# A change to a kernel

A Trainium2 kernel in Tile. Each change is traced through the code before it is run; then its result is given, and at the end why.

## The inputs

From the reference program:

~~~python
D_MODEL = 1024
BATCH = 1
SEQ = 256
DEPTH = 1
CHUNK = 64
CONV_DIM = D_MODEL
CONV_WIDTH = 31
GLA_HEADS = 4
GLA_DK = D_MODEL // 2
GLA_DV = D_MODEL
GLA_HK = GLA_DK // GLA_HEADS
GLA_HV = GLA_DV // GLA_HEADS
GATE_RANK = 16
GATE_TAU = 16.0
N_GROUPS = 8
EXPERTS_PER_GROUP = 8
N_EXPERTS = N_GROUPS * EXPERTS_PER_GROUP
TOP_K = 2
D_EXPERT = D_MODEL // 2
MOE_BLOCK = 128
LN_EPS = 1e-5
RMS_EPS = 1e-6
DEEPNORM_ALPHA = (2.0 * DEPTH) ** 0.25
DEEPNORM_BETA = (8.0 * DEPTH) ** -0.25
IN_SPLITS = (CONV_DIM, CONV_DIM, GLA_DK, GLA_DK, GLA_DV, GLA_DV, GATE_RANK, D_MODEL, D_MODEL)
D_IN_PROJ = sum(IN_SPLITS)
PLE_DIM = 256
EPS = 1e-6
LRU_WIDTH = 1024
LRU_BLOCKS = 8
LRU_BLOCK = LRU_WIDTH // LRU_BLOCKS
LRU_CONV = 4
LRU_C = 8.0
N_HEADS = 8
HEAD_DIM = 128
N_KV_HEADS = 2
GROUP = N_HEADS // N_KV_HEADS
ATTN_WIDTH = N_HEADS * HEAD_DIM
KV_WIDTH = N_KV_HEADS * HEAD_DIM
IDX_HEADS = 8
IDX_DIM = 64
TOPK_MAX = 256
Q_BLOCK = 128
N_BUCKETS = 32
MAX_DISTANCE = 128
D_FF = 3072
def setup_inputs(seed=0):
    out = dict(first_inputs(seed))
    for name, value in second_inputs(seed + 1).items():
        if name != "x":
            out[name + "_2"] = value
    return out
def setup_inputs(seed=0):
    import zlib
    import numpy as np
    out = dict(_drawn_inputs(seed))
    spreads = {}
    factors = {'b_in': 3.885,
     'conv_b': 3.681,
     'conv_ln_g': 2.86,
     'conv_ln_b': 5.34,
     'b_conv_out': 4.132,
     'b_gate_up': 3.554,
     'gla_norm_g': 3.708,
     'b_router_group': 6.873,
     'b_router_expert': 7.423,
     'lru_conv_b_2': 4.165,
     'lru_ba_2': 64.0,
     'lru_bx_2': 43.147,
     'q_norm_2': 8.0,
     'k_norm_2': 8.0,
     'ffn_conv_b_2': 8.0,
     'ple_norm_2': 7.568}
    for name, (base, spread) in spreads.items():
        noise = np.random.default_rng([zlib.crc32(name.encode()), seed]).standard_normal(out[name].shape)
        drawn = base * np.exp(spread * noise) if base else spread * noise
        out[name] = __import__('jax').numpy.asarray(drawn.astype(out[name].dtype))
    for name, factor in factors.items():
        out[name] = (out[name] * factor).astype(out[name].dtype)
    return out
~~~

## The kernel

This version passes the check below. Parts that the changes do not touch are left out, as marked.

~~~python
import math
from contextlib import ExitStack
import numpy as np
import concourse.bass as bass
import concourse.tile as tile
from concourse import mybir
F32 = mybir.dt.float32
F32R = mybir.dt.float32r
I32 = mybir.dt.int32
U32 = mybir.dt.uint32
AF = mybir.ActivationFunctionType
ALU = mybir.AluOpType
AX = mybir.AxisListType
PSUM = bass.MemoryType.PSUM
T = 256
D = 1024
P = 128
KC = D // P
NT = T // P
# ... lines 20 to 23 left out
N_EXP = 64
CAP = 32
# ... lines 26 to 52 left out
NVEC = _pack(VEC, [
# ... lines 54 to 56 left out
    ("q_norm", 1), ("k_norm", 1), ("fconv_w", 72), ("fconv_b", 24), ("ln1_b", 8), ("ln1_g", 8), ("mix_norm", 8),
])
NROW = _pack(ROW, [
    ("b_k", 512), ("b_v", 1024), ("b_out", 1024),
    ("ln1_g", 1024), ("ln1_b", 1024), ("ln2_g", 1024), ("ln2_b", 1024),
    ("ffn_norm", 1024), ("ple_norm", 1024), ("b_rt", 72),
])
NCON = _pack(CON, [("ident", 128), ("sl", 128), ("su", 128), ("cind", 2), ("iota", 64), ("causal", 128), ("buck", 384)])
# ... lines 65 to 69 left out
def consts():
# ... lines 71 to 75 left out
    put("ident", np.eye(P))
# ... lines 77 to 88 left out
def layout(inp):
# ... lines 90 to 92 left out
    out["x"] = np.ascontiguousarray(x.reshape(NT, P, D).transpose(1, 0, 2)).reshape(P, NT * D)
# ... lines 94 to 114 left out
    wm = np.empty((N_EXP, 6, P, 2, 1024), np.float32)
    wm[:, 0:4, :, :, 0:512] = g["w1"][0].reshape(N_EXP, 4, 2, P, 512).transpose(0, 1, 3, 2, 4)
    wm[:, 0:4, :, :, 512:1024] = g["w3"][0].reshape(N_EXP, 4, 2, P, 512).transpose(0, 1, 3, 2, 4)
    wm[:, 4:6] = g["w2"][0].reshape(N_EXP, 4, P, 2, 512).transpose(0, 3, 2, 1, 4).reshape(N_EXP, 2, P, 2, 1024)
    out["wm"] = wm.reshape(N_EXP, 6, P, 2048)
    w2 = g["w_in_2"][0]
    lx, lg, qq, kk, vv, qi, ki, wi, ga, gb = np.split(w2, np.cumsum([1024, 1024, 1024, 256, 256, 512, 64, 8, 1024])[:9], axis=1)
# ... lines 122 to 128 left out
    out["w2"] = np.concatenate(parts, 0)
    w = np.concatenate([ki, wi], 1)
    out["wsm2"] = np.ascontiguousarray(w.reshape(KC, P, -1).transpose(1, 0, 2)).reshape(P, -1)
    wab = np.concatenate([g["lru_wa_2"][0], g["lru_wx_2"][0]], 0)
    out["wab"] = np.ascontiguousarray(wab.transpose(1, 0, 2)).reshape(P, 16 * P)
    pT = g["p_2"][0, 0].T.reshape(2, P, T).transpose(1, 0, 2).reshape(P, 2 * T)
    wp = g["w_ple_proj_2"][0].reshape(2, P, 2, 512).transpose(2, 1, 0, 3).reshape(2, P, D)
    out["wpp"] = np.ascontiguousarray(np.concatenate([wp, np.stack([pT, pT])], 2))
    out["rel"] = np.ascontiguousarray(g["rel_bias_2"])
    vec = {
# ... lines 139 to 144 left out
        "fconv_w": g["ffn_conv_w_2"][0], "fconv_b": g["ffn_conv_b_2"][0], "ln1_b": g["ln1_b"][0], "ln1_g": g["ln1_g"][0], "mix_norm": g["mix_norm_2"][0],
    }
    out["vec"] = np.ascontiguousarray(np.concatenate([_pcol(vec[n]) for n in VEC], 1))
    row = {
# ... lines 149 to 151 left out
        "ffn_norm": g["ffn_norm_2"][0], "ple_norm": g["ple_norm_2"][0],
# ... lines 153 to 157 left out
class Part:
    def __init__(self, ts, i):
        self.ts, self.i = ts, i
    def __getitem__(self, at):
        p, k, t = at
# ... lines 163 to 169 left out
class Builder:
    def __init__(self, tc, I, ctx):
        self.tc, self.nc, self.I = tc, tc.nc, I
# ... lines 173 to 175 left out
        self.after, self.ready, self.held = None, [], []
# ... lines 177 to 180 left out
        self.ring = pool(name="ring", bufs=N_RING[0])
        self.small = pool(name="small", bufs=2)
        self.psum = pool(name="psum", bufs=8, space=PSUM)
# ... lines 184 to 187 left out
        self.x1 = self.cpool.tile([P, NT, D], F32, tag="x1", name="x1")
        self.pa, self.pb = pool(name="pa", bufs=1), pool(name="pb", bufs=1)
        self.gain = self.cpool.tile([P, D], F32, tag="gain", name="gain")
# ... lines 191 to 193 left out
    def t(self, pool, shape, tag, dt=F32, bufs=None):
        kw = {} if bufs is None else {"bufs": bufs}
        return pool.tile(shape, dt, tag=tag, name=self.nm(tag), **kw)
# ... lines 197 to 201 left out
    def c(self, name):
        o, n = CON[name]
        return self.con[:, o:o + n]
    def row(self, pool, name, tag=None, n=None, bufs=None):
        o, w = ROW[name]
        t = self.t(pool, [P, w], tag or name, bufs=bufs)
        self.nc.sync.dma_start(t, self.I["row"][0:1, o:o + w].to_broadcast([P, w]))
        return t
    def spread_row(self, t, name):
        nc = self.nc
        o, w = ROW[name]
        nc.scalar.dma_start(t[0:1, :], self.I["row"][0:1, o:o + w])
        def part(c):
            ps = self.ps()
# ... lines 216 to 223 stand in the diff
        self.nc.sync.dma_start(w, src)
        return w
    def next_w(self):
        self.wi += 1
        if self.ready:
            return self.ready.pop(0)
        return self.load(self.W[self.wi - 1])
    def pump(self, n=None):
        if n is None:
# ... lines 233 to 239 left out
    def split(self, src, shape, pool, tag="hl"):
        nc = self.nc
        hi = self.t(pool, shape, tag + "h", F32R, bufs=3)
        lo = self.t(pool, shape, tag + "l", F32R, bufs=2)
        n = 2 if self.wi == 1 else 1
        lo_after, self.lo_after = self.lo_after, None
        def late(i):
            r = self.after[i] if self.after is not None else lo_after if i else None
            return self.tc.issue_after(r.ins) if r is not None else ExitStack()
        for i in range(n):
            ks = slice(i * shape[1] // n, (i + 1) * shape[1] // n)
            with late(0):
                nc.scalar.copy(hi[:, ks], src[:, ks])
            with late(1):
                nc.vector.tensor_tensor(lo[:, ks], src[:, ks], hi[:, ks].bitcast(F32), ALU.subtract)
        self.pump(self.npump)
        return hi, lo
    def weights(self, k):
        v = lambda a: a.rearrange("p (k c) -> p k c", k=k)
        if self.held:
            hi, lo = self.held.pop(0)
# ... lines 261 to 271 stand in the diff
    def proj_T(self, n, xh, xl, evac, j0=0):
        nc = self.nc
        for j in range(j0, j0 + n):
            whole = self.wi in self.whole
            fresh = bool(self.held)
            if not whole:
                hi, lo = self.weights(8)
            ps = self.ps().rearrange("p (m t) -> p m t", m=2)
            if whole:
                w = self.next_w().rearrange("p (k c) -> p k c", k=8)
# ... lines 282 to 289 left out
            for m in range(2):
                o = ps[:, m, :]
                ms = slice(m * P, (m + 1) * P)
                hh = [(hi, xh, k) for k in range(8)]
                hl = [(hi, xl, k) for k in range(8)]
                lh = [(lo, xh, k) for k in range(8)]
                seq = hh + lh + hl if fresh else [p for q in zip(hh, hl) for p in q] + lh
                for i, (w, y, k) in enumerate(seq):
# ... lines 298 to 301 left out
    def proj_cat(self, j, xh, xl, evac):
        nc = self.nc
        if self.held:
            return self.proj_T(1, xh, xl, evac, j)
        hi, lo = self.weights(8)
        e = self.t(self.cat, [P, 2, T], "e")
        for m in range(2):
            ps = self.ps()
            ms = slice(m * P, (m + 1) * P)
            for k in range(8):
                nc.tensor.matmul(ps, hi[:, k, ms], xh.both(k), start=(k == 0), stop=(k == 7), skip_group_check=True)
            o = ps[:, :T]
            for k in range(8):
                nc.tensor.matmul(o, lo[:, k, ms], xh[:, k, :], start=False, stop=(k == 7), skip_group_check=True)
            if m == 0:
                self.pump(self.npump)
            nc.scalar.copy(e[:, m, :], ps[:, T:])
            nc.vector.tensor_tensor(e[:, m, :], o, e[:, m, :], ALU.add)
        evac(j, e)
    def proj_tok(self, nk, xh, xl, evac, ahead=False):
        nc = self.nc
        pss = [self.ps() for _ in range(NT)]
        for kg in range(nk):
            hi, lo = self.weights(4)
            for t in range(NT):
                ts = slice(t * P, (t + 1) * P)
                for i in range(4):
                    k = 4 * kg + i
                    nc.tensor.matmul(pss[t], xh[:, k, ts], hi[:, i, :], start=(k == 0), stop=False)
                    nc.tensor.matmul(pss[t], xl[:, k, ts], hi[:, i, :], start=False, stop=False)
                for i in range(4):
                    k = 4 * kg + i
                    nc.tensor.matmul(pss[t], xh[:, k, ts], lo[:, i, :], start=False, stop=(k == 4 * nk - 1))
                if t == 0:
                    self.pump(self.npump)
                    if ahead and kg == nk - 1:
                        self.split_ahead()
        for t in range(NT):
            evac(t, pss[t])
# ... lines 341 to 347 left out
    def norm_gain(self, st, t, y, out, g):
# ... lines 349 to 353 left out
        for c in range(2):
            cs = slice(c * 512, (c + 1) * 512)
            r = nc.vector.scalar_tensor_tensor(out[:, cs], y[c], mv[:, 0:1], g[:, cs], ALU.subtract, ALU.mult)
        return rs, r
    def norm_end(self, out, rs, b):
        for c in range(2):
            cs = slice(c * 512, (c + 1) * 512)
            self.nc.vector.scalar_tensor_tensor(out[:, cs], out[:, cs], rs, b[:, cs], ALU.mult, ALU.add)
    def setup(self):
        nc, I = self.nc, self.I
# ... lines 364 to 366 left out
        self.xt = self.t(self.ring, [P, KC, T], "w")
        w = self.t(self.ring, [P, 2048], "w")
        for h in range(2):
            hs = slice(4 * h, 4 * h + 4)
            nc.sync.dma_start(self.xt[:, hs, :], I["xT"].rearrange("p (k t) -> p k t", k=KC)[:, hs, :])
            nc.sync.dma_start(w[:, h * 1024:(h + 1) * 1024], I["w1"][0][:, h * 1024:(h + 1) * 1024])
        self.ready += [w, self.load(I["w1"][1])]
        self.wsm = self.t(cp, [P, KC, 88], "wsm")
        self.rel = self.t(cp, [32, 8], "rel")
        nc.sync.dma_start(self.wsm, I["wsm"].rearrange("p (k c) -> p k c", k=KC))
        nc.sync.dma_start(self.vec, I["vec"])
        nc.sync.dma_start(self.con, I["con"])
        nc.sync.dma_start(self.rel, I["rel"])
        o, n = ROW["b_rt"]
        self.b_rt = self.t(cp, [P, n], "b_rt")
        nc.sync.dma_start(self.b_rt[0:1, :], I["row"][0:1, o:o + n])
    def block1(self):
        nc, I, tc = self.nc, self.I, self.tc
        self.W, self.wi = I["w1"], 0
        ident = self.c("ident")
        with ExitStack() as es:
            self.hl = es.enter_context(tc.tile_pool(name="hl1", bufs=3, side="right"))
            late = es.enter_context(tc.tile_pool(name="late", bufs=2, side="right"))
            front = es.enter_context(ExitStack())
            self.moe_ctx = ExitStack()
            s = self.s1 = self.moe_ctx.enter_context(tc.tile_pool(name="s1", bufs=5))
            self.g8 = self.moe_ctx.enter_context(tc.tile_pool(name="g8", bufs=4))
# ... lines 394 to 397 left out
            def q4(shape):
                if not rest:
                    w = self.t(self.g8, [P, 2, 1024], "w")
# ... lines 401 to 405 left out
            xh, xl = s8([P, KC, T], F32R), s8([P, KC, T], F32R)
            for h in range(2):
                hs = slice(4 * h, 4 * h + 4)
                nc.scalar.copy(xh[:, hs, :], xtv[:, hs, :])
                nc.vector.tensor_tensor(xl[:, hs, :], xtv[:, hs, :], xh[:, hs, :].bitcast(F32), ALU.subtract)
            gup = self.t(g4, [P, 513], "gup")
            nc.sync.dma_start(gup, I["gup"])
# ... lines 413 to 430 left out
            def dec1():
                for t in range(NT):
                    ps = self.ps()
                    lps.append(ps)
# ... lines 435 to 437 left out
            def dec2():
                nc.scalar.activation(ed, ed, AF.Ln, bias=1.0)
                for t in range(NT):
                    nc.vector.scalar_tensor_tensor(la[:, t, :], lps[t], 0.0, ed[:, t, :], ALU.min, ALU.subtract)
# ... lines 442 to 455 left out
            acc = self.t(self.pa, [P, 8, T], "w")
# ... lines 457 to 465 left out
            pa = {}
            def ev_g(j, o):
                sg = e2([P, 2, T])
                for i in range(2):
                    m = 2 * j + i
                    nc.scalar.activation(sg[:, i, :], o[:, i, :], AF.Sigmoid, bias=self.v("b_g", m))
                    nc.vector.scalar_tensor_tensor(u[:, m, :], pa[j][:, i, :], self.v("b_a", m), sg[:, i, :], ALU.add, ALU.mult)
                self.bg += [lambda m=m, k=k: tap(m, k) for k in reversed(range(CW)) for m in (2 * j, 2 * j + 1)]
            for i in range(4):
                self.proj_T(1, xh, xl, pa.__setitem__, i)
                self.proj_T(1, xh, xl, ev_g, i)
# ... lines 477 to 481 left out
            self.proj_tok(2, xh, xl, ev_k)
# ... lines 483 to 487 left out
            self.proj_T(2, xh, xl, ev_q)
# ... lines 489 to 494 left out
            self.proj_T(4, xh, xl, ev_r)
            vt = self.x1
            bv = self.row(self.pb, "b_v", "w")
            for c in range(2):
                cs = slice(c * 512, (c + 1) * 512)
                self.proj_tok(2, xh, xl, lambda t, o: nc.vector.tensor_tensor(vt[:, t, cs], o, bv[:, cs], ALU.add))
            oh, ol = self.t(late, [P, 8, T], "m", F32R), self.t(late, [P, 8, T], "m", F32R)
            states, pso, rso = [], {}, {}
            def state(t, hp):
                if hp == 0:
                    states.extend([q4([P, 4, 256]) for _ in range(2)])
                pss = [self.ps() for _ in range(2)]
                for i in range(2):
                    h = 2 * hp + i
                    for b in range(2):
                        r = b * 64
                        nc.tensor.matmul(pss[b][:, i * 256:(i + 1) * 256], kt[r:r + 64, t, h * P:(h + 1) * P],
                                         vt[r:r + 64, t, h * 256:(h + 1) * 256], start=True, stop=True, tile_position=(r, 0))
                for b in range(2):
                    n = 2 * t + b
                    st, ps = states[n], pss[b]
                    if n == 0:
                        nc.scalar.copy(st[:, 2 * hp:2 * hp + 2, :], ps.rearrange("p (i v) -> p i v", i=2))
# ... lines 518 to 538 left out
            def outT(t, hp):
# ... lines 540 to 544 left out
                for i in range(4):
                    nc.tensor.transpose(ps[:, i * P:(i + 1) * P], og[:, i * P:(i + 1) * P], ident)
# ... lines 547 to 553 left out
            def gate(b0):
# ... lines 555 to 559 left out
                self.proj_T(4, xh, xl, ev)
                return sg
            self.early = [self.load(I["wm"][0, 0], s), self.load(I["wm"][0, 1], self.pb)]
# ... lines 563 to 575 left out
            self.early += [self.load(I["wm"][0, 2 + j], p) for j, p in enumerate((s, s, self.g8))]
            mh, ml = self.t(late, [P, 8, T], "m", F32R), self.t(late, [P, 8, T], "m", F32R)
            def ev_c(j, o):
# ... lines 579 to 585 left out
                nc.scalar.copy(mh[:, js, :], sv)
                nc.vector.tensor_tensor(ml[:, js, :], sv, mh[:, js, :].bitcast(F32), ALU.subtract)
            self.proj_T(4, zh, zl, ev_c)
            self.early.append(self.load(I["wm"][0, 5], self.pa))
# ... lines 590 to 592 left out
            nc.sync.dma_start(x1, I["x"].rearrange("p (t d) -> p t d", t=NT))
            self.load_gain("b_out")
            for t in range(NT):
                nc.vector.scalar_tensor_tensor(x1[:, t, :], x1[:, t, :], ALPHA, self.gain, ALU.mult, ALU.add)
            self.load_gain("ln1_b")
            nc.scalar.mul(self.gain, self.gain, ALPHA)
# ... lines 599 to 604 left out
            def rbias0():
# ... lines 606 to 609 left out
                nc.scalar.copy(self.b_rt[0:1, :], ps[0:1, :72])
            def rbias1():
                ps = self.ps()
                nc.tensor.matmul(ps[:, :72], self.ones[0:1, :], self.b_rt[0:1, :], start=True, stop=True)
                nc.scalar.copy(self.b_rt, ps[:, :72])
# ... lines 615 to 617 left out
            def rcenter():
# ... lines 619 to 622 left out
                nc.vector.scalar_tensor_tensor(wr, ps[:, :72].rearrange("p (o n) -> p o n", o=1).to_broadcast([P, KC, 72]), -1.0 / D, wr,
                                               ALU.mult, ALU.add)
            pl = []
            def xT(c, t):
                ps = self.ps()
                ts = slice(t * P, (t + 1) * P)
                for i in range(4):
                    f = 4 * c + i
                    nc.tensor.transpose(ps[:, i * P:(i + 1) * P], x1[:, t, f * P:(f + 1) * P], ident)
                nc.scalar.copy(x1T[:, 4 * c:4 * c + 4, ts], ps.rearrange("p (i t) -> p i t", i=4))
            def logits(c, t):
                if c == 0:
                    pl.append(self.ps())
# ... lines 636 to 653 left out
            with tc.issue_after(r.ins):
                for t in range(NT):
                    for c in range(2):
                        nc.tensor.matmul(self.acc[t][c], ident, self.gain[:, c * 512:(c + 1) * 512], start=True, stop=True)
# ... lines 658 to 660 left out
    def conv_norm(self, acc, s8, q4, g4, zs):
# ... lines 662 to 676 left out
        def n1b():
            ps = self.ps()
            nc.tensor.matmul(ps[:, :T], self.ones, red[0], start=True, stop=True)
            nc.scalar.mul(mean, ps[:, :T], 1.0 / D)
            pv.extend([self.ps(), self.ps()])
        def n2(h):
            hs = slice(4 * h, 4 * h + 4)
            nc.vector.tensor_tensor(acc[:, hs, :], acc[:, hs, :], bc(mean), ALU.subtract)
# ... lines 685 to 687 left out
        def n3():
# ... lines 689 to 691 left out
            for t in range(NT):
                rs = self.t(self.small, [P, 1], "crs")
                self.rpow(rs, pv[t][:, 0:1], 1.0 / D, LN_EPS)
                nc.vector.tensor_scalar(diag[:, t, :], self.c("ident"), rs, None, ALU.mult)
        def n3b():
            ps = self.ps()
            nc.tensor.matmul(ps[:, :T], self.ones, diag.rearrange("p t c -> p (t c)"), start=True, stop=True)
            rstd.append(ps[:, :T])
            zs.extend([s8([P, 8, T], F32R), s8([P, 8, T], F32R)])
        def n4(h):
# ... lines 702 to 706 left out
            nc.scalar.copy(zh[:, hs, :], acc[:, hs, :])
            nc.vector.tensor_tensor(zl[:, hs, :], acc[:, hs, :], zh[:, hs, :].bitcast(F32), ALU.subtract)
        n1()
        self.fg += [n1b, lambda: n2(0), lambda: n2(1), n3, n3b, lambda: n4(0), lambda: n4(1)]
    def route(self, q, sel, ind):
        nc = self.nc
        ident = self.c("ident")
        nc.scalar.copy(sel[:, 0, :], self.c("su"))
        nc.scalar.copy(sel[:, 1, :], self.ones)
        room = [0]
        def sm(shape):
# ... lines 718 to 720 left out
            for i, d in enumerate(shape[:1:-1]):
# ... lines 722 to 730 left out
        last = lambda a: a.rearrange("p (t o) -> p t o", o=1).to_broadcast(B8)
# ... lines 732 to 735 left out
        nc.vector.tensor_tensor(oh, gl, last(gm), ALU.is_equal)
        nc.vector.scalar_tensor_tensor(oh, oh, -100.0, io8, ALU.mult, ALU.add)
        nc.vector.tensor_reduce(im, oh, AX.X, ALU.min)
        nc.vector.tensor_tensor(oh, oh, last(im), ALU.is_equal)
# ... lines 740 to 757 left out
        ps = self.ps()
# ... lines 759 to 766 left out
        def weights():
            v1, v2 = v8[:, :, 0:1].rearrange("p t o -> p (t o)"), v8[:, :, 1:2].rearrange("p t o -> p (t o)")
            nc.vector.tensor_tensor(d, v2, v1, ALU.subtract)
            nc.vector.tensor_tensor(ex, gl, last(gm), ALU.subtract)
            nc.scalar.activation(d, d, AF.Exp)
            nc.scalar.activation(ex, ex, AF.Exp)
            nc.vector.tensor_tensor(e1, el, last(v1), ALU.is_equal)
            nc.vector.tensor_scalar(od, d, 1.0, -1.0, ALU.subtract, ALU.mult)
            nc.vector.tensor_tensor(e1, e1, last(od), ALU.mult)
            nc.vector.tensor_tensor(e1, e1, last(d), ALU.add)
# ... lines 777 to 780 left out
            nc.vector.tensor_tensor(e1, e1, last(w1), ALU.mult)
# ... lines 782 to 786 left out
    def residual(self, ln):
        nc = self.nc
        g, y = ln[:, 0:D], ln[:, D:2 * D]
        def part(t):
            nc.vector.scalar_tensor_tensor(y, self.x1[:, t, :], ALPHA, g, ALU.mult, ALU.mult)
            for c in range(2):
                nc.tensor.matmul(self.acc[t][c], self.c("ident"), y[:, c * 512:(c + 1) * 512], start=False, stop=True,
                                 skip_group_check=True)
        return [lambda t=t: part(t) for t in range(NT)]
    def gather(self, G, xg, ne, e0=0):
        nc = self.nc
        cs, n = slice(e0 * CAP, ne * CAP), (ne - e0) * CAP
        def part(k):
            ps = self.ps()
            for t in range(NT):
                nc.tensor.matmul(ps[:, :n], self.x1[:, t, k * P:(k + 1) * P], G[:, t, cs], start=(t == 0), stop=(t == NT - 1))
            if k % 2:
                nc.scalar.activation(xg[:, k, cs], ps[:, :n], AF.Identity, bias=self.v("ln1_b", k), scale=self.v("ln1_g", k))
            else:
                nc.vector.tensor_scalar(xg[:, k, cs], ps[:, :n], self.v("ln1_g", k), self.v("ln1_b", k), ALU.mult, ALU.add)
        return [lambda k=k: part(k) for k in range(KC)]
    def expert(self, wts, xg, c0, ys, r0, q, fill=None, rest=None, pre=()):
        nc = self.nc
        fill = list(fill or [])
        def more(r):
            if fill:
                with self.tc.issue_after(r.ins):
# ... lines 814 to 817 left out
        pa = self.ps()
        for k in range(KC):
            for f in pre[k + 2:k + 3]:
                f()
            w = wts[k // 2][:, (k % 2) * 1024:(k % 2 + 1) * 1024]
            for j in range(4):
                r = nc.tensor.matmul(pa[j * 32:(j + 1) * 32, :256], xg[:, k, c0:c0 + CAP], w[:, j * 256:(j + 1) * 256],
# ... lines 825 to 828 left out
        nc.scalar.activation(h, pa[0:64, :256], AF.Silu)
        nc.vector.tensor_tensor(h, h, pa[64:128, :256], ALU.mult)
        pt = self.ps()
        for i in range(2):
            nc.tensor.transpose(pt[:, i * 64:(i + 1) * 64], h[:, i * P:(i + 1) * P], self.c("ident")[0:64, 0:64])
        hT = self.t(q, [P, 2, 2, CAP], "hT")
        nc.vector.tensor_copy(hT, pt[:, 0:128].rearrange("p (i a c) -> p i a c", i=2, a=2))
        for c in range(2):
            py = [self.ps() for _ in range(2)]
            for k in range(4):
                w = wts[4 + c][:, k * 512:(k + 1) * 512]
# ... lines 840 to 842 left out
            for j in range(4):
                eng = nc.scalar.copy if j % 2 else nc.vector.tensor_copy
# ... lines 845 to 848 left out
    def combine(self, WT, ys, rows=P):
        def part(c, t):
            self.nc.tensor.matmul(self.acc[t][c], WT[:rows, t * P:(t + 1) * P], ys[:rows, c * 512:(c + 1) * 512],
                                  start=False, stop=True, skip_group_check=True)
        return [lambda c=c, t=t: part(c, t) for c in range(2) for t in range(NT)]
    def moe(self):
        nc, tc = self.nc, self.tc
        wm = self.I["wm"]
        with ExitStack() as es:
# ... lines 858 to 865 left out
            weights = self.route(self.t(s, [P, D], "ys"), sel, self.t(s, [P, T], "WT", F32R)[:, 0:P].rearrange("p (t e) -> p t e", t=NT))
            rk, wt = self.rk, self.wt
            iota = self.c("iota")
            turn = [self.s1, self.pb, self.s1, self.s1, self.g8, self.pa] + [self.ring2] * N_RING[1] + [self.g8] * 3 \
                + [self.s1] + [self.ring] * N_RING[0] + [ring3] * N_RING[2] + [self.s1]
            self.nl = 6
            n3, first = [0], {i: self.t(ring3, [P, 2048], f"w{i}", bufs=1) for i in range(N_RING[2])}
            def load(src):
                if self.early:
                    return self.early.pop(0)
                pool = turn[self.nl % len(turn)]
                self.nl += 1
                if pool is self.pa and e >= 59:
                    pool = ring3
                if pool is ring3:
                    i = RING3[n3[0] % N_RING[2]]
                    n3[0] += 1
                    w = first.pop(i) if i in first else self.t(ring3, [P, 2048], f"w{i}", bufs=1)
                    nc.sync.dma_start(w, src)
                    return w
                return load(src) if pool is self.pb and self.rb is not None else self.load(src, pool)
            self.rb = None
            for g in range(16):
# ... lines 889 to 901 left out
                if g < 15:
                    WT, ys = self.t(s, [P, T], "WT"), self.t(s, [P, D], "ys")
                else:
                    w = self.t(self.s1, [P, 2048], "w")
                    WT, ys = w[:, D:D + T], w[:, 0:D]
                def slot_weights():
# ... lines 908 to 910 left out
                    for t in range(NT):
                        nc.tensor.transpose(ps[ns, t * P:(t + 1) * P], W[:, t, ns], self.c("ident"))
                    nc.scalar.copy(WT[ns], ps[ns, :T])
# ... lines 914 to 917 left out
                for i in range(ne):
                    e = 4 * g + i
                    if e < Z_MIN:
                        wts = [load(wm[e, j]) for j in range(6)]
                    else:
                        x = bass.ds(nc.sync.value_load(order[0:1, e:e + 1], min_val=Z_MIN, max_val=N_EXP - 1), 1)
                        wts = [load(wm[x, j].rearrange("o p c -> (o p) c")) for j in range(6)]
                    if e == 59:
                        lgb = self.t(self.pa, [P, 2048], "w")
                        lg, lb = lgb[:, 0:D], lgb[:, D:]
# ... lines 928 to 935 left out
                    r = self.expert(wts, xg, i * CAP, ys, i * CAP, q, fill, rest, pre if e == 0 else ())
# ... lines 937 to 942 left out
                    if e == 9:
                        ln1 = self.t(self.s1, [P, 2048], "w")
                        ln1_row = self.spread_row(ln1[:, 0:D], "ln1_g")
# ... lines 946 to 949 left out
                        self.rb = self.t(self.pb, [P, 8, T], "w")
                    j = N_BIAS * (e - E_BIAS)
                    if 0 <= j < T:
                        self.early_bias(j, min(N_BIAS, T - j), self.rel)
                late = WT, ys
                if g != 14:
                    with tc.issue_after(r.ins):
                        for f in comb[1:] if g == 15 else self.combine(WT, ys):
                            f()
            st = self.t(self.small, [P, NT, 2, 6], "bst", bufs=1)
# ... lines 960 to 973 stand in the diff
        iota = self.c("iota")
        w, v = w.rearrange("p t c -> p (t c)"), v.rearrange("p t c -> p (t c)")
        sh, ns, tmp = w[:, 0:64], w[:, 64:128], w[:, 128:256].rearrange("p (t e) -> p t e", t=NT)
        isz, key, order, z, sel = v[:, 0:64], v[:, 64:128], v[:, 128:192], v[:, 192:193], v[:, 194:196]
        nc.vector.tensor_scalar(key, cnt, 0.5, None, ALU.is_lt)
        nc.vector.scalar_tensor_tensor(key, iota, Z_MIN - 0.5, key, ALU.is_gt, ALU.mult)
        nc.vector.scalar_tensor_tensor(key, key, -100.0, iota, ALU.mult, ALU.add)
        nc.vector.tensor_reduce(z, key, AX.X, ALU.min)
        nc.vector.tensor_scalar(z, z, 100.0, N_EXP - 1.0, ALU.add, ALU.min)
        nc.vector.tensor_scalar(sh, iota, z, None, ALU.is_ge)
# ... lines 984 to 1003 left out
    def moe_rest_tables(self, cnt, s):
# ... lines 1005 to 1016 left out
        nc.vector.tensor_tensor(st, en, nb, ALU.subtract)
# ... lines 1018 to 1022 left out
    def moe_rest(self, tabs, rk, wt, s, q, lst):
# ... lines 1024 to 1027 left out
        with tc.If(total > 0):
            with tc.For_i(0, total, 1):
# ... lines 1030 to 1040 left out
                nc.vector.tensor_scalar(a, st, jc, -1.0, ALU.subtract, ALU.mult)
                nc.vector.scalar_tensor_tensor(a, a, 1.0, S, ALU.add, ALU.mult)
                nc.vector.tensor_reduce(ef[:, 1:2], a, AX.X, ALU.add)
                nc.vector.tensor_scalar(ef[:, 1:2], ef[:, 1:2], S[:, 63:64], float(CAP), ALU.subtract, ALU.mult)
                G = self.t(s, [P, NT, CAP], "rG", bufs=1)
                Wr = self.t(s, [P, NT, CAP], "rW", bufs=1)
                rw = self.t(s, [P, NT, 2], "rrw", bufs=1)
                for t in range(NT):
                    for i, src in enumerate((rk, wt)):
                        nc.vector.tensor_tensor(a, S, src[:, t, :], ALU.mult)
                        nc.vector.tensor_reduce(rw[:, t, i:i + 1], a, AX.X, ALU.add)
                    nc.vector.tensor_tensor(rw[:, t, 0:1], rw[:, t, 0:1], ef[:, 1:2], ALU.subtract)
                    nc.vector.tensor_scalar(G[:, t, :], iota[:, 1:CAP + 1], rw[:, t, 0:1], None, ALU.is_equal)
# ... lines 1054 to 1060 stand in the diff
                xg = tail[:, D + T:D + 2 * T].rearrange("p (k c) -> p k c", k=KC)
                for f in self.gather(G, xg, 1):
                    f()
                ps = self.ps()
                for t in range(NT):
                    nc.tensor.transpose(ps[0:CAP, t * P:(t + 1) * P], Wr[:, t, :], self.c("ident"))
                nc.vector.tensor_copy(WT[0:CAP, :], ps[0:CAP, :T])
                self.expert(wts, xg, 0, ys, 0, q)
                for f in self.combine(WT, ys, CAP):
                    f()
# ... lines 1071 to 1076 left out
        ps = self.ps()
        for i in range(n):
            j = j0 + i
            x = 127 - j if j < 128 else 127 + 128 - (j - 128)
            nc.tensor.matmul(ps[:, i * 8:(i + 1) * 8], self.con[0:32, o + x:o + x + P], rel, start=True, stop=True)
        nc.vector.tensor_copy(self.rb[:, :, j0:j0 + n], ps[:, :n * 8].rearrange("p (j h) -> p h j", h=8))
    def sq_half(self, ss, t, c):
        return self.nc.scalar.activation(self.ps(), self.x1[:, t, c * 512:(c + 1) * 512], AF.Square, scale=D ** -0.5, accum_out=ss[:, t, c:c + 1])
    def rms_scale(self, ss, t):
        nc = self.nc
        m, rs = self.t(self.small, [P, 1], "rms"), self.t(self.small, [P, 1], "rrs")
        nc.vector.tensor_scalar(m, ss[:, t, 0:1], ss[:, t, 1:2], RMS_EPS, ALU.add, ALU.add)
        nc.gpsimd.tensor_tensor(rs, m, self.mhalf[:, :1], ALU.pow)
# ... lines 1090 to 1096 stand in the diff
        rs = self.rms_scale(ss, t)
        xs = self.t(q, [P, D], "q", bufs=self.nq)
        for b in range(2):
            bs = slice(b * 512, (b + 1) * 512)
            nc.vector.scalar_tensor_tensor(xs[:, bs], self.x1[:, t, bs], rs, self.gain[:, bs], ALU.mult, ALU.mult)
            ps = self.ps()
            for i in range(4):
                f = 4 * b + i
                nc.tensor.transpose(ps[:, i * P:(i + 1) * P], xs[:, f * P:(f + 1) * P], self.c("ident"))
            ks, ts = slice(4 * b, 4 * b + 4), slice(t * P, (t + 1) * P)
            r = self.split_psum(hi[:, ks, ts], lo[:, ks, ts], ps.rearrange("p (i t) -> p i t", i=4))
        return r[1]
    def rms_cols(self, dgs, hi, lo, name):
        nc = self.nc
        pss = [self.ps().rearrange("p (i t) -> p i t", i=2) for _ in range(4)]
        for t in range(NT):
            for k in range(KC):
                nc.tensor.matmul(pss[k // 2][:, k % 2, t * P:(t + 1) * P], self.x1[:, t, k * P:(k + 1) * P], dgs[t], start=True, stop=True)
        for k in range(KC):
            ps, g = pss[k // 2][:, k % 2, :], self.v(name, k)
            r = (nc.scalar.activation(hi[:, k, :], ps, AF.Copy, scale=g),
                 nc.vector.scalar_tensor_tensor(lo[:, k, :], ps, g, hi[:, k, :].bitcast(F32), ALU.mult, ALU.subtract))
        return r
# ... lines 1120 to 1136 left out
    def ple(self, c):
        nc = self.nc
        w = self.t(self.ring, [P, 2048], "w")
        nc.sync.dma_start(w[:, 0:1536], self.I["wpp"][c])
        def part(t):
            ps = self.ps()
            for k in range(2):
                nc.tensor.matmul(ps, w[:, D + k * T + t * P:D + k * T + (t + 1) * P], w[:, k * 512:(k + 1) * 512],
                                 start=(k == 0), stop=(k == 1))
            return ps
        return part
    def block2(self, out, dgs):
        nc, I, tc = self.nc, self.I, self.tc
        self.W, self.wi, self.whole = I["w2"], 0, ()
        x = self.x1
        ident = self.c("ident")
        def q4(shape, dt=F32):
            return self.t(qp, shape, "q", dt)
        with ExitStack() as es:
            self.hl = es.enter_context(tc.tile_pool(name="hl2", bufs=3))
            s = es.enter_context(tc.tile_pool(name="s2", bufs=6))
            inner = es.enter_context(ExitStack())
            qp = inner.enter_context(tc.tile_pool(name="q2", bufs=7))
            self.nq = 7
            def s8(shape, dt=F32):
                return self.t(s, shape, "s", dt)
            c8 = self.t(self.small, [P, 8], "c8", bufs=1)
            self.softplus_neg(c8, self.v("lam", 0, 8))
# ... lines 1165 to 1174 stand in the diff
            yh, yl = s8([P, 8, T], F32R), s8([P, 8, T], F32R)
            cw = VEC["lconv_w"][0]
            lr = []
            def gates(m):
                self.after = None
                ua, r, ii = lr[m // 4]
                i = m % 4
                ps = self.ps()
                nc.tensor.matmul(ps[:, 0:T], wab[:, m, :], ua[:, i, :], start=True, stop=True)
                nc.tensor.matmul(ps[:, T:2 * T], wab[:, 8 + m, :], ua[:, i, :], start=True, stop=True)
# ... lines 1185 to 1204 left out
            for g in range(2):
                ua = q4([P, 4, T])
                lr.append((ua, q4([P, 4, T]), q4([P, 4, T])))
# ... lines 1208 to 1218 left out
                self.proj_T(2, xh, xl, ev_x, 2 * g)
# ... lines 1220 to 1224 left out
            kv = self.t(at, [P, NT, 512], "kv")
            self.proj_tok(2, xh, xl, lambda t, o: nc.scalar.copy(kv[:, t, :], o))
            vv = kv[:, :, 256:512]
            kT = self.t(at, [P, 2, T], "kT")
            gk = self.t(self.small, [P, 1], "gk")
            nc.vector.tensor_tensor(gk, self.v("q_norm"), self.v("k_norm"), ALU.mult)
            def knorm():
                for t in range(NT):
                    ss = self.t(self.small, [P, 2], "kss")
                    rs = self.t(self.small, [P, 2], "krs")
                    for h in range(2):
                        e = self.t(at, [P, T], "rl", bufs=2)[:, :P]
                        nc.scalar.activation(e, kv[:, t, h * P:(h + 1) * P], AF.Square, accum_out=ss[:, h:h + 1])
                    self.rpow(rs, ss, 1.0 / P, RMS_EPS)
                    for h in range(2):
                        nc.vector.tensor_scalar(kv[:, t, h * P:(h + 1) * P], kv[:, t, h * P:(h + 1) * P], rs[:, h:h + 1], None, ALU.mult)
            def ktrans():
                psk = self.ps()
                for t in range(NT):
                    for h in range(2):
                        nc.tensor.transpose(psk[:, h * T + t * P:h * T + (t + 1) * P], kv[:, t, h * P:(h + 1) * P], ident)
                nc.scalar.mul(kT, psk.rearrange("p (h t) -> p h t", h=2), gk)
            bg(knorm)
            qT = self.t(self.pa, [P, 8, T], "w")
            pss = [self.ps() for _ in range(NT)]
            def ev_q(j, o):
                nc.vector.tensor_copy(qT[:, 2 * j:2 * j + 2, :], o)
                e = self.t(at, [P, 2, T], "qs", bufs=2)
                nc.scalar.activation(e, o, AF.Square)
                def sums():
                    for m in range(2):
                        for t in range(NT):
                            nc.tensor.matmul(pss[t][:, 2 * j + m:2 * j + m + 1], e[:, m, t * P:(t + 1) * P], self.ones[:, 0:1], start=True, stop=True)
                self.fg += [nop, sums]
            self.proj_T(4, xh, xl, ev_q)
            rq = self.t(at, [P, NT, 8], "rq")
            def qnorm():
                for t in range(NT):
                    self.rpow(rq[:, t, :], pss[t][:, 0:8], 1.0 / P, RMS_EPS)
                nc.vector.tensor_scalar(rq, rq, 128.0 ** -0.5, None, ALU.mult)
            self.fg.append(qnorm)
            qiT = q4([P, 4, T])
            self.proj_T(2, xh, xl, lambda j, o: nc.scalar.copy(qiT[:, 2 * j:2 * j + 2, :], o))
            wsm2 = self.t(self.ring, [P, KC, 72], "w")
            nc.sync.dma_start(wsm2, I["wsm2"].rearrange("p (k c) -> p k c", k=KC))
            wsh, wsl = self.split(wsm2, [P, KC, 72], self.hl)
            kiT = self.t(at, [P, T], "kiT")
            ps = self.ps()
            for k in range(KC):
                nc.tensor.matmul(ps[0:72, :T], wsh[:, k, :], xh[:, k, :], start=(k == 0), stop=False)
                nc.tensor.matmul(ps[0:72, :T], wsh[:, k, :], xl[:, k, :], start=False, stop=False)
                nc.tensor.matmul(ps[0:72, :T], wsl[:, k, :], xh[:, k, :], start=False, stop=(k == KC - 1))
            wiT = self.t(at, [P, 2, T], "qs", bufs=2)[:, 0, :]
            nc.scalar.copy(wiT[64:72, :], ps[64:72, :T])
            for r in (0, 64):
                nc.scalar.copy(kiT[r:r + 64, :], ps[0:64, :T])
            wis = self.t(at, [P, NT, 8], "wis")
            def wiswap():
                ps = self.ps()
                for t in range(NT):
                    nc.tensor.transpose(ps[:, t * 8:(t + 1) * 8], wiT[64:72, t * P:(t + 1) * P], ident[64:72, 64:72])
                nc.vector.tensor_scalar(wis, ps[:, :16].rearrange("p (t h) -> p t h", t=NT), 8.0 ** -0.5, None, ALU.mult)
            cz = self.c("causal")
            nm = self.t(at, [P, P], "nm")
            nc.vector.tensor_scalar(nm, cz, 1.0, 3.0e38, ALU.subtract, ALU.mult)
            neg = [self.t(at, [P, T], "sc%d" % t) for t in range(NT)]
            pair = []
            def score(t, h):
# ... lines 1293 to 1300 left out
                e = self.t(at, [P, T], "rl", bufs=2)
# ... lines 1302 to 1310 left out
            def top8(t, i):
# ... lines 1312 to 1315 left out
                if i == 7:
# ... lines 1317 to 1319 left out
                    nc.vector.tensor_scalar(sc[:, :n], sc[:, :n], 1.0, 1.0e30, ALU.subtract, ALU.mult)
# ... lines 1321 to 1325 left out
            def soft(t, h):
# ... lines 1327 to 1329 left out
                L = self.t(at, [P, T], "L", bufs=5)
# ... lines 1331 to 1343 left out
            def probT(t, h):
                L = Ls.pop((t, h))
                pt = self.ps()
                for b in range(t + 1):
                    nc.tensor.transpose(pt[:, b * P:(b + 1) * P], L[:, b * P:(b + 1) * P], ident)
                if t == 0:
                    nc.scalar.copy(PT0[:, h, :], pt[:, :P])
                else:
                    nc.scalar.copy(PT1[:, :, h, :], pt[:, :2 * P].rearrange("p (b t) -> p b t", b=2))
# ... lines 1353 to 1367 left out
            def ev_l(j, o):
                i = slice(2 * (j % 2), 2 * (j % 2) + 2)
                js = slice(2 * j, 2 * j + 2)
                gl = self.t(at, [P, 2, T], "qs", bufs=2)
                nc.scalar.activation(gl, o, AF.Gelu_apprx_tanh)
                nc.vector.tensor_tensor(gl, gl, lr[j // 2][0][:, i, :], ALU.mult)
                nc.scalar.copy(yh[:, js, :], gl)
                nc.vector.tensor_tensor(yl[:, js, :], gl, yh[:, js, :].bitcast(F32), ALU.subtract)
            self.proj_T(4, xh, xl, ev_l)
            self.npump = 2
            m1 = s8([P, 8, T])
            for g in range(2):
                sg = q4([P, 4, T])
                self.proj_T(2, xh, xl, lambda j, o: nc.scalar.activation(
# ... lines 1382 to 1385 left out
            self.proj_T(4, xh, xl, lambda j, o: nc.scalar.activation(
# ... lines 1387 to 1401 left out
            def ev_b(j, o):
                m = slice(2 * j, 2 * j + 2)
                sv = sgb[j // 2][:, 2 * (j % 2):2 * (j % 2) + 2, :]
                nc.vector.scalar_tensor_tensor(sv, sv, 1.0, o, ALU.add, ALU.mult)
                nc.vector.tensor_tensor(m1[:, m, :], m1[:, m, :], sv, ALU.add)
                nc.scalar.copy(mh[:, m, :], m1[:, m, :])
                nc.vector.tensor_tensor(ml[:, m, :], m1[:, m, :], mh[:, m, :].bitcast(F32), ALU.subtract)
            self.proj_T(4, oh, ol, ev_b)
            def ev_o(c, t, o, f):
                cs = slice(c * 512, (c + 1) * 512)
                xc = x[:, t, cs]
# ... lines 1413 to 1433 stand in the diff
            self.nq = 4
            self.cat = es.enter_context(tc.tile_pool(name="cat", bufs=3))
            fw = VEC["fconv_w"][0]
            hh, hl = [], []
            for i in range(12):
                gt = q4([P, 2, T])
                if i % 4 == 0:
                    pl, tg = (s, "s") if i < 8 else (sf, "sf")
                    hh.append(self.t(pl, [P, 8, T], tg, F32R))
                    hl.append(self.t(pl, [P, 8, T], tg, F32R))
# ... lines 1444 to 1455 left out
                def ev_fu(j, o):
# ... lines 1457 to 1459 left out
                    nc.scalar.copy(h, gt)
                    nc.vector.tensor_tensor(l, gt, h.bitcast(F32), ALU.subtract)
                self.proj_cat(i, xh, xl, ev_fg)
                self.proj_cat(i, xh, xl, ev_fu)
            class Cat:
                def __init__(self, ts):
                    self.ts = ts
                def __getitem__(self, i):
                    return self.ts[i[1] // 8][:, i[1] % 8, i[2]]
            ss = self.t(self.small, [P, NT, 2], "rss")
            for c in range(2):
                self.proj_tok(6, Cat(hh), Cat(hl), lambda t, o: ev_o(c, t, o, 1.0), ahead=c == 1)
            xh, xl = ple_norm(1)
            for c in range(2):
                cs = slice(c * 512, (c + 1) * 512)
# ... lines 1475 to 1481 stand in the diff
def kernel(**inputs):
    import concourse.bacc as bacc
    from concourse.bass_utils import run_bass_kernel_spmd
    nc = bacc.Bacc("TRN2", target_bir_lowering=False, num_devices=1)
    lay = layout(inputs)
    arrays, I = {}, {}
    for name, a in lay.items():
        arrays[f"in_{name}_dram"] = a
        I[name] = nc.dram_tensor(f"in_{name}_dram", a.shape, mybir.dt.from_np(a.dtype), kind="ExternalInput").ap()
    out = nc.dram_tensor("out_0_dram", (1, T, D), F32, kind="ExternalOutput").ap()
    with tile.TileContext(nc) as tc, ExitStack() as ctx:
        b = Builder(tc, I, ctx)
        b.setup()
        b.block1()
        ss = b.moe()
        b.block2(out[0], ss)
    r = run_bass_kernel_spmd(nc, [arrays], core_ids=[0])
    return r.results[0]["out_0_dram"]
~~~

## The check

Each version is built for the chip and then run in the instruction-level simulator with its race detector on. The run must end, and the outputs must be finite and agree with the reference within bounds. A version can fail by a data race, a semaphore race, a deadlock, NaN or inf, wrong values, a read of memory that it has not written, or a refusal by the build. The simulator fills memory that was never written with NaN and refuses most reads of bytes that still belong to an earlier tile. Tile gives a tile its slot at its first write; tiles of one tag take their slots in the order in which the code first writes them, while other ready work may be reordered; a deadlock over slots is found when the kernel is built.

## Change 1, to the kernel above

~~~diff
--- before.py
+++ after.py
@@ -216,8 +216,10 @@
             nc.tensor.matmul(ps, self.ones[0:1, :], t[0:1, c:c + 512], start=True, stop=True)
             nc.scalar.copy(t[:, c:c + 512], ps)
         return [lambda c=c: part(c) for c in range(0, w, 512)]
-    def load_gain(self, name):
+    def load_gain(self, name, place=None):
         o, w = ROW[name]
+        if place is not None:
+            self.gain = place
         self.nc.sync.dma_start(self.gain, self.I["row"][0:1, o:o + w].to_broadcast([P, w]))
     def load(self, src, pool=None):
         w = self.t(pool or self.ring, [P, 2048], "w")
@@ -261,11 +263,12 @@
             self.pump(self.npump)
             return v(hi), v(lo)
         return self.split(v(self.next_w()), [P, k, 2048 // k], self.hl)
-    def split_ahead(self):
+    def split_ahead(self, after=None):
         w = self.next_w()
         hi, lo = self.t(self.hl, [P, 2048], "hlh", F32R, bufs=3), self.t(self.hl, [P, 2048], "hll", F32R, bufs=2)
         self.nc.scalar.copy(hi, w)
-        self.nc.vector.tensor_tensor(lo, w, hi.bitcast(F32), ALU.subtract)
+        with self.tc.issue_after(after.ins) if after is not None else ExitStack():
+            self.nc.vector.tensor_tensor(lo, w, hi.bitcast(F32), ALU.subtract)
         self.held.append((hi, lo))
     def split_psum(self, hi, lo, ps):
         return self.nc.scalar.copy(hi, ps), self.nc.vector.tensor_tensor(lo, ps, hi.bitcast(F32), ALU.subtract)
@@ -960,14 +963,22 @@
             for c in range(2):
                 for t in range(NT):
                     self.ln_stats(st, t, c, self.acc[t][c])
+            part = self.ple(0)
+            self.wab = self.load(self.I["wab"])
+            self.ready += [self.load(self.I["w2"][j]) for j in range(2)]
+            pss = [part(0)]
             self.moe_rest(tabs, rk, wt, s, q, st)
+            pss.append(part(1))
+            self.pp0 = self.gain.rearrange("p (t c) -> p t c", t=NT)
             ss, dgs = self.t(self.small, [P, NT, 2], "rss"), []
             for t in range(NT):
                 self.norm_end(self.x1[:, t, :], self.norm_gain(st, t, self.acc[t], self.x1[:, t, :], lg)[0], lb)
                 for c in range(2):
                     last = self.sq_half(ss, t, c)
                 dgs.append(self.rms_diag(ss, t))
-            self.after = last, None
+            with tc.issue_after(last.ins):
+                for t in range(NT):
+                    nc.scalar.copy(self.pp0[:, t, :], pss[t])
             return dgs
     def leave_out(self, cnt, rk, wt, w, v):
         nc = self.nc
@@ -1054,7 +1065,7 @@
                     nc.vector.tensor_scalar(Wr[:, t, :], G[:, t, :], rw[:, t, 1:2], None, ALU.mult)
                 nc.vector.tensor_scalar(jc, jc, 1.0, None, ALU.add)
                 e = nc.sync.value_load(ei[0:1, 0:1], min_val=0, max_val=N_EXP - 1)
-                wts = [self.load(self.I["wm"][bass.ds(e, 1), j].rearrange("o p c -> (o p) c"), self.s1 if j < 2 else self.ring)
+                wts = [self.load(self.I["wm"][bass.ds(e, 1), j].rearrange("o p c -> (o p) c"), self.s1 if j < 2 else self.g8)
                        for j in range(6)]
                 tail = self.t(self.s1, [P, 2048], "w")
                 ys, WT = tail[:, 0:D], tail[:, D:D + T]
@@ -1090,7 +1101,7 @@
         return rs
     def rms_diag(self, ss, t):
         dg = self.c("buck")[:, t * P:(t + 1) * P]
-        self.nc.vector.tensor_scalar(dg, self.c("ident"), self.rms_scale(ss, t), None, ALU.mult)
+        self.dg_end = self.nc.vector.tensor_scalar(dg, self.c("ident"), self.rms_scale(ss, t), None, ALU.mult)
         return dg
     def rms_T(self, ss, q, hi, lo, t):
         nc = self.nc
@@ -1165,10 +1176,10 @@
             nc8 = self.t(self.small, [P, 8], "nc8", bufs=1)
             nc.vector.tensor_scalar(nc8, c8, -8.0, None, ALU.mult)
             nc.vector.tensor_scalar(c8, c8, 8.0, None, ALU.mult)
-            wab = self.load(I["wab"]).rearrange("p (n d) -> p n d", n=16)
+            wab = self.wab.rearrange("p (n d) -> p n d", n=16)
+            self.split_ahead(self.dg_end)
             xh, xl = s8([P, KC, T], F32R), s8([P, KC, T], F32R)
-            self.after = self.after[0], self.rms_cols(dgs, xh, xl, "mix_norm")[1]
-            self.load_gain("ffn_norm")
+            self.after = self.rms_cols(dgs, xh, xl, "mix_norm")
             at = inner.enter_context(tc.tile_pool(name="at", bufs=1))
             bg = self.bg.append
             self.npump = 1
@@ -1413,21 +1424,24 @@
                 nc.vector.scalar_tensor_tensor(xc, o, f, xc, ALU.mult, ALU.add)
                 self.sq_half(ss, t, c)
             ss = self.t(self.small, [P, NT, 2], "rss")
+            self.load_gain("ffn_norm", self.t(at, [P, NT, 512], "kv").rearrange("p t c -> p (t c)"))
             for c in range(2):
                 self.proj_tok(2, mh, ml, lambda t, o: ev_o(c, t, o, 0.5), ahead=c == 1)
-            pp = self.t(self.pa, [P, NT, D], "w")
+            ppb = self.t(self.pa, [P, 2 * D], "w")
+            pp = [self.pp0, ppb[:, 0:D].rearrange("p (t c) -> p t c", t=NT)]
             def ple_norm(c):
                 ts = [s8([P, 4, 2, T], F32R) for _ in range(2)]
                 hi, lo = Part(ts, 0), Part(ts, 1)
-                part, pss = self.ple(c), []
+                part, pss = self.ple(1) if c else None, []
                 for t in range(NT):
-                    pss.append(part(t))
+                    if c:
+                        pss.append(part(t))
                     self.lo_after = self.rms_T(ss, qp, hi, lo, t)
-                for t in range(NT):
-                    nc.scalar.copy(pp[:, t, c * 512:(c + 1) * 512], pss[t])
+                for t, ps in enumerate(pss):
+                    nc.scalar.copy(pp[1][:, t, :], ps)
                 return hi, lo
             xh, xl = ple_norm(0)
-            self.load_gain("ple_norm")
+            self.load_gain("ple_norm", ppb[:, D:])
             inner.close()
             qp = es.enter_context(tc.tile_pool(name="q3", bufs=4))
             sf = es.enter_context(tc.tile_pool(name="sf", bufs=2))
@@ -1475,7 +1489,7 @@
                 def ev_p(t, o):
                     e = self.t(qp, [P, 512], "q", bufs=4)
                     nc.scalar.activation(e, o, AF.Sigmoid)
-                    nc.vector.tensor_tensor(e, e, pp[:, t, cs], ALU.mult)
+                    nc.vector.tensor_tensor(e, e, pp[c][:, t, :], ALU.mult)
                     nc.vector.tensor_tensor(e, e, x[:, t, cs], ALU.add)
                     nc.sync.dma_start(out[t * P:(t + 1) * P, cs], e)
                 self.proj_tok(2, xh, xl, ev_p)
~~~

### Trace

1. The diff in order.
- `load_gain` takes `place` and may rebind `self.gain`.
- `split_ahead` takes `after` and orders the Vector subtract behind it.
- `moe` adds `self.ple(0)`, `self.wab`, and two `w2` loads into `ready`, all in `ring` tag "w". `part(0)` goes before `moe_rest` and `part(1)` after it, in two PSUM banks. The results are copied into `pp0`, a view of the old gain tile.
- `moe_rest` loads weights 2 to 5 from `g8`, not `ring`.
- `rms_diag` records `dg_end`.
- `block2` uses `self.wab`, splits ahead, and sets `self.after` from both results of `rms_cols`.
- The ffn gain moves to tag "kv" of `at`. `ppb` in `pa` holds the second projection half and the ple gain. `ple_norm` projects only for c=1, and `ev_p` reads `pp[c]`.

2. Values of the projection. `ple` fills `w[:, 0:1536]`. The reads are `D+k*T+t*P` to at most 1024+256+128+128=1536, and `k*512` to 1024, so only written bytes are read. `part(0)` and `part(1)` mean t=0 and t=1 with c=0. The copies fill `pp0[:, 0, :]` and `pp0[:, 1, :]`, 512 columns each, all 1024 of the gain tile. For c=1, `self.ple(1)` runs twice into `pp[1][:, t, :]`, columns 0 to 1023 of `ppb`. `ev_p` reads `pp[c][:, t, :]` against `x[:, t, cs]`. The old indexing by `t` and `cs` named the same values. The Scalar engine reads PSUM and writes fp32 SBUF here, which is legal.

3. Does `pp0` destroy a gain still needed? The last printed gain reader before it is `nc.tensor.matmul(self.acc[t][c], ident, self.gain[...])` in `block1`. The `pp0` copies come later and the tile's dependencies are tracked. `rms_cols` takes its gain from `vec`. The next gain reader is `rms_T` in `ple_norm(0)`, after `load_gain("ffn_norm", ...)` has rebound the name to "kv". `self.pp0` keeps the old view, in `cpool`, until `ev_p`. No later write reaches it in the printed lines.

4. Is the "kv" slot free? `at` has one buffer for it, and the old `kv` has `knorm`, `ktrans` and the `vv` readers. The attention output feeds `self.proj_T(4, oh, ol, ev_b)`, which precedes the new tile in the code, so the new DMA waits for earlier readers. The shape is [P,2,512], merged to 1024 columns, equal to the row's 1024. Its readers are the two `rms_T` calls of `ple_norm(0)`, before `inner.close()`. The pool reuse then waits on those reads.

5. `ppb` is [P,2048], the size of the former [P,2,1024]. `load_gain("ple_norm", ppb[:, D:])` writes columns 1024 to 2047 after `ple_norm(0)`. `ple_norm(1)` reads them through `self.gain` and writes 0 to 1023. The halves are disjoint, and each is written before being read. The earlier `qT` of the same tag is done with attention.

6. PSUM during `moe_rest`. There are 8 banks; `self.acc` holds 4 and `pss[0]` one, leaving 3. `gather` uses one at a time. The weight transpose uses one, freed by `tensor_copy(WT...)`. `expert` takes `pa`, freed after the two reads into `h`; `pt`, freed after `hT`; then `py`, two per c. For c=0 that is two of three banks. For c=1 the next pair waits on the copies to `ys`, which depend on nothing later. The peak need is 2, or 3 with overlap, so it fits. `combine` adds into `acc` banks, never into `pss[0]`, and the Trainium skill's PSUM page confines a `first_mm` clear to its own bank, so `pss[0]` keeps its finished sum. Lines 1030 to 1040 are not printed, so their PSUM use cannot be counted.

7. After the loop, `part(1)` makes 6 banks held. Each `sq_half` takes one of the remaining 2, with no reader to hold it. `acc` is last read by `norm_gain`. The `pp0` copies follow `last`, whose own inputs do not need them. `rms_cols` then wants 4 banks. The `acc` banks come free without needing anything from it, so there is no cycle.

8. `g8` for the leftover experts. It has 4 buffers and j=2..5 asks for four tiles per trip. The `turn` list counts one `g8` plus three, four in all, so the regular experts cycle every slot and the final readers are expert matmuls before the loop. `s1` still supplies j=0,1 and `tail`, unchanged. On each trip the four are read by `expert` and released within the body. Each is [P,2048] under tag "w", 8 KiB, the size of [P,2,1024].

9. The ring across the loop. The order of first writes is ple `w`, `wab`, `w2[0]`, `w2[1]`. The ple tile is released only by `part(1)`, after the conditional; `wab` in `gates`; the other two in `block2`. All four are first written before `moe_rest`. Would the ring have four slots? `N_RING` is on an omitted line. With three, `w2[1]` would need a release from behind the conditional. The previous leftover code took exactly four ring tiles per trip (`s1 if j < 2 else ring`). That is consistent with four slots but does not prove them. The move of those loads to `g8` frees the ring for exactly these four. No printed line contradicts four.

10. Weight order. `block2` sets `self.wi = 0`. `split_ahead` calls `next_w`, giving wi=1 and `ready.pop(0)` = `w2[0]`. The first `weights(8)` pops `held` without raising wi. The next call gives wi=2 and `w2[1]`, then wi=3 loads `W[2]`. The order is exact. `ready` from `setup` was emptied by the first two weights of `block1`. `fresh` changes the matmul order to hh, lh, hl, the same 24 products. The split tiles are 2048 columns, viewed as [8,256]. `wab` is 16*128=2048 columns, so its load matches too.

11. Ordering edges. The subtract follows `dg_end`, an earlier Vector instruction. `self.after` now holds the Scalar activation and Vector subtract of `rms_cols`, indexed by 0 and 1 in `late`, whose users are on the same engines. The `hi` copy needs only `w2[0]` and a fresh `hl` slot. None of these points backward. The removed `self.after = last, None` ordered issue only; the data waits remain tracked.

12. The riskiest new access is the ple weight tile and `pss[0]` held over the runtime loop. The bank count of step 6 closes the PSUM half, and the move to `g8` answers the ring half if the ring has four slots. Ranked after it are the gain's two new homes, closed by steps 4 and 5. The forecast is a pass, with a slot deadlock as the remaining risk.

Verdict before the run: it passes the check (chance of passing: 80 in 100).

### Result

The version deadlocked.

~~~text
DeadlockException: Deadlock detected!
Tile ps_1454_10599 (needed by I-10531, BassTileConditionalBlock from kernel.py::1039) is waiting for a slot of tag 'ps' of pool 'psum' (bufs=8); only 5 of that tag's slots are held (by ps_1439_10514, ps_271_2639, ps_272_2640, ps_273_2641, ps_274_2642), but this control-flow block can't start until as many are free as its body uses.
Tile w_1514_10995 (needed by I-10996, InstDMACopy from kernel.py::226) is waiting for a slot of tag 'w' of pool 'ring' (bufs=4); all of that tag's slots are held by w_1435_10506, w_1436_10508, w_1437_10510, w_1438_10512.
If the tiles on a line above must be live at the same time, raise bufs= for their tag or give some of them another tag.
  line 1506, in kernel: with tile.TileContext(nc) as tc, ExitStack() as ctx:
~~~

## Trying a fix

The first line says that the conditional block cannot start while five of the eight `ps` slots are held. Four numbered 271 to 274 are likely `self.acc`; ps_1439_10514 is the `part(0)` result in `pss[0]`. Before the change four slots were free and the block built, now three are, so it reserves four before starting, whatever peak step 6 counts inside it. `pss[0]` is released only by the `pp0` copy, issued after `last`, behind the block. The second line follows: the four ring tiles are the ple weights, `wab` and two `w2` tiles, and the first is released by `part(1)`, also behind the block. The repair must leave four banks free at the block. Projecting both halves after `moe_rest` does so and keeps every early load and the gain tile's reuse.

~~~diff
--- before.py
+++ after.py
@@ -967,7 +967,6 @@
             self.wab = self.load(self.I["wab"])
             self.ready += [self.load(self.I["w2"][j]) for j in range(2)]
-            pss = [part(0)]
             self.moe_rest(tabs, rk, wt, s, q, st)
-            pss.append(part(1))
+            pss = [part(t) for t in range(NT)]
             self.pp0 = self.gain.rearrange("p (t c) -> p t c", t=NT)
             ss, dgs = self.t(self.small, [P, NT, 2], "rss"), []
~~~

Only the four accumulator banks stay held at the block, as in the passing kernel. The four ring tiles may stay held across it, since its weights now come from `g8` and `s1`. Afterwards six banks are held and the `sq_half` tiles rotate through two, so the copies can follow `last`; `part(1)` then frees the ring slot that the second line wants. The remaining risk is a fault in `g8` or the new gain places that the deadlock hid. Chance of passing: 86 in 100.

The patched version passed the check.

The pass confirms that keeping `pss[0]` from spanning the block cures the fault; the version was not run on a chip. That the block reserves exactly four slots, and that `ps_271` to `ps_274` are `self.acc`, is inferred, since part of the body and the lines that create `self.acc` are not printed. The patch gives up the projection of t=0 ahead of the block. The "both halves" that the patch projects are the two token tiles of c=0, not the two column halves. Copying `pss[0]` out before `moe_rest`, without the edge, would be another place to mend; it was not tried.

## Why change 1 failed

This control-flow block can't start until as many slots are free as its body uses, as the message puts it. `last` reads `x1`, which comes from `self.acc` with the block's `combine` sums, so `issue_after(last.ins)` tied a slot that the block needed to the block's own result. Before the change no projection tile was taken ahead of the block.

On a chip. The build stops while the instructions are being ordered, so no program exists and nothing reaches a chip.

The trace in hindsight. Step 6 went wrong: "The peak need is 2, or 3 with overlap, so it fits". It assumed a hand-counted peak although it admitted that some lines of the body were not printed, and it took "`gather` uses one at a time" from code order, though parts for different `k` can overlap. The message requires more than three.

Step 7, "so there is no cycle", tested the `pp0` copies only against banks wanted after the loop. Its "whose own inputs do not need them" overlooks that `last` needs the block, and that the block needs the slot that a copy frees. Step 11 leaves out the edge on the `pp0` copies, so neither step followed `pss[0]` from its first write before `moe_rest` to its release after `last`.

Step 2 says that `self.ple(1)` runs twice; it is called once, and the `part` that it returns runs twice. This did not decide the result.

Step 9 inferred, without claiming proof, that the ring has four slots, and `bufs=4` confirms it. Step 12 relied on step 6 to close "the PSUM half", which was false, and so placed the residual risk in the ring rather than in PSUM. The patched version left the ring's order of loads as it was and passed.

To carry over. When a change takes a tile before a runtime control-flow block, of a tag that the block's body also uses, and releases it after, check whether an `issue_after` edge or a data dependence ties the release to work that needs the block's result. Then compare the free slots with what the whole body reserves, and do not rely on a hand-counted peak.
